# A change to a kernel

A Trainium2 kernel in raw Bass. Each change is traced through the code before it is run; then its result is given, and at the end why.

## The inputs

From the reference program:

~~~python
D_MODEL = 1024
BATCH = 1
SEQ = 256
DEPTH = 2
N_HEADS = 8
QK_NOPE_DIM = 128
QK_ROPE_DIM = 64
QK_DIM = QK_NOPE_DIM + QK_ROPE_DIM
V_HEAD_DIM = 128
Q_LORA_RANK = 384
KV_LORA_RANK = 256
ROPE_THETA = 10000.0
Q_BLOCK = 128
POOL_WINDOWS = (2, 4, 8, 16)
N_POOL_GROUPS = 4
POOL_GROUP_DIM = 128
POOL_DIM = N_POOL_GROUPS * POOL_GROUP_DIM
N_BRANCHES = 2
IN_DIM = POOL_DIM + Q_LORA_RANK + KV_LORA_RANK + QK_ROPE_DIM + N_BRANCHES * D_MODEL
SPLIT_POINTS = (POOL_DIM,
                POOL_DIM + Q_LORA_RANK,
                POOL_DIM + Q_LORA_RANK + KV_LORA_RANK,
                POOL_DIM + Q_LORA_RANK + KV_LORA_RANK + QK_ROPE_DIM)
D_FF = 2816
NORM_EPS = 1e-6
kernel_name = "macaron_gated_pool_mla_trunk"
_drawn_inputs = setup_inputs
def setup_inputs(seed: int = 0) -> dict:
    key = jax.random.key(seed)
    ks = jax.random.split(key, 24)
    f32 = jnp.float32
    def w(k, shape, fan_in):
        return jax.random.normal(k, shape, f32) * (fan_in ** -0.5)
    def gain(k, shape):
        return 1.0 + 0.02 * jax.random.normal(k, shape, f32)
    L, D = DEPTH, D_MODEL
    offsets = jax.random.randint(ks[1], (BATCH, 1), 0, 4096, dtype=jnp.int32)
    positions = offsets + jnp.arange(SEQ, dtype=jnp.int32)[None, :]
    return {
        "x": jax.random.normal(ks[0], (BATCH, SEQ, D), f32),
        "positions": positions,
        "norm_ffn1": gain(ks[2], (L, D)),
        "ffn1_up": w(ks[3], (L, D, 2 * D_FF), D),
        "ffn1_down": w(ks[4], (L, D_FF, D), D_FF),
        "norm_mix": gain(ks[5], (L, D)),
        "w_in": w(ks[6], (L, D, IN_DIM), D),
        "b_gate": 0.02 * jax.random.normal(ks[7], (L, N_BRANCHES * D), f32),
        "pool_maps": w(ks[8], (L, N_POOL_GROUPS, POOL_GROUP_DIM, POOL_GROUP_DIM), POOL_GROUP_DIM),
        "pool_scale": 1.0 + 0.1 * jax.random.normal(ks[9], (L, POOL_DIM), f32),
        "w_pool_proj": w(ks[10], (L, POOL_DIM, D), POOL_DIM),
        "q_latent_norm": gain(ks[11], (L, Q_LORA_RANK)),
        "w_uq": w(ks[12], (L, Q_LORA_RANK, N_HEADS * QK_DIM), Q_LORA_RANK),
        "kv_latent_norm": gain(ks[13], (L, KV_LORA_RANK)),
        "w_ukv": w(ks[14], (L, KV_LORA_RANK, N_HEADS * (QK_NOPE_DIM + V_HEAD_DIM)), KV_LORA_RANK),
        "w_attn_proj": w(ks[15], (L, N_HEADS * V_HEAD_DIM, D), N_HEADS * V_HEAD_DIM),
        "w_out": w(ks[16], (L, D, D), D),
        "norm_ffn2": gain(ks[17], (L, D)),
        "ffn2_up": w(ks[18], (L, D, 2 * D_FF), D),
        "ffn2_down": w(ks[19], (L, D_FF, D), D_FF),
        "final_norm": gain(ks[20], (D,)),
    }
def setup_inputs(seed=0):
    import zlib
    import numpy as np
    out = dict(_drawn_inputs(seed))
    spreads = {}
    factors = {'norm_ffn1': 4.667,
     'norm_mix': 4.07,
     'b_gate': 8.0,
     'q_latent_norm': 8.0,
     'kv_latent_norm': 8.0,
     'norm_ffn2': 5.67,
     'final_norm': 2.956}
    for name, (base, spread) in spreads.items():
        noise = np.random.default_rng([zlib.crc32(name.encode()), seed]).standard_normal(out[name].shape)
        drawn = base * np.exp(spread * noise) if base else spread * noise
        out[name] = __import__('jax').numpy.asarray(drawn.astype(out[name].dtype))
    for name, factor in factors.items():
        out[name] = (out[name] * factor).astype(out[name].dtype)
    return out
~~~

## The kernel

This version passes the check below. Parts that the changes do not touch are left out, as marked.

~~~python
import numpy as np
from contextlib import ExitStack
import concourse.bass as bass
from concourse import mybir
F32 = mybir.dt.float32
F32R = mybir.dt.float32r
I32 = mybir.dt.int32
ACT = mybir.ActivationFunctionType
ALU = mybir.AluOpType
AX = mybir.AxisListType
P = 128
S, D, DEPTH = 256, 1024, 2
TB = S // P
KD = D // P
HEADS, NOPE, ROPE, VD = 8, 128, 64, 128
QK = NOPE + ROPE
QR, KVR = 384, 256
# ... lines 18 to 24 left out
SCALE = float(QK) ** -0.5
# ... lines 26 to 30 left out
WARM = 24
RING = 3
N512 = 512
# ... lines 34 to 39 stand in the diff
M_PP = M_PAIR + 2 * PAIRS
M_AP = M_PP + 2
M_WO = M_AP + 4
# ... lines 43 to 47 left out
assert GROUPS % RING == 0 and FFN2_0 % RING == 0 and FFN_GROUPS % RING == 0
ROUND = 1.5 * 2.0 ** 23
TWO_PI = (6.28125, float(np.float32(0.0019350051879882812)), 3.0199159819344e-07)
# ... lines 51 to 58 stand in the diff
def shape_constants():
    ident = np.eye(P, dtype=np.float32)
    causal = np.where(np.arange(P)[:, None] >= np.arange(P)[None, :], 0.0, MASKED).astype(np.float32)
    t = np.arange(S)
    window = np.zeros((S, PG, S), np.float32)
    inv_count = np.zeros((PG, S), np.float32)
    for g, w in enumerate(WINDOWS):
        inside = (t[:, None] <= t[None, :]) & (t[:, None] > t[None, :] - w)
        count = np.minimum(t + 1, w)
        window[:, g] = inside - np.eye(S) * count[None, :]
        inv_count[g] = np.float32(1.0) / count.astype(np.float32)
    window = np.concatenate([window[:P].reshape(P, -1), window[P:, :, P:].reshape(P, -1)], axis=1)
    half = ROPE // 2
    freq = np.float32(THETA) ** (-np.arange(0, ROPE, 2, dtype=np.float32) / np.float32(ROPE))
    freq = freq.astype(np.float32)
# ... lines 74 to 80 stand in the diff
    rotary = np.stack([np.concatenate([a, b], axis=1) for a, b in
                       ((freq_f, freq_t), (phase_f, phase_t), (sign_f, sign_t))], axis=1)
    return {
        "c_ident": ident, "c_causal": causal, "c_window": window.astype(np.float32),
        "c_inv_count": np.ascontiguousarray(inv_count[None, :, :RAMP]), "c_rotary": rotary.astype(np.float32),
    }
class Event:
    def __init__(self, sem, per_layer, first=0):
        self.sem, self.per_layer, self.first = sem, per_layer, first
    def upto(self, layer, n):
        return layer * self.per_layer + (n + self.first)
def trunk(nc, x_in, positions, gains, ffn1_up, ffn1_down, w_in, b_gate, pool_maps, pool_scale,
          w_pool_proj, q_latent_norm, w_uq, kv_latent_norm, w_ukv, w_attn_proj, w_out,
          ffn2_up, ffn2_down, c_ident, c_causal, c_window, c_inv_count, c_rotary, out):
    with ExitStack() as ctx:
        def sb(name, shape, dt=F32):
            return ctx.enter_context(nc.sbuf_tensor(name, shape, dt))
        def sem(name):
            return ctx.enter_context(nc.semaphore(name))
        def event(name, per_layer, first=0):
            return Event(sem(name), per_layer, first)
        x = sb("x", [P, TB, D])
        xs = sb("xs", [P, TB, D])
        raw = sb("raw", [P, RING, GROUP])
        w_hi = sb("w_hi", [P, RING, GROUP], F32R)
        w_lo = sb("w_lo", [P, RING, GROUP], F32R)
        xT = sb("xT", [P, 2, KD, S], F32R)
        pair1 = sb("pair1", [P, 2, KD, S], F32R)
        small_T = sb("small_T", [P, 2, 4 * S], F32R)
        latT = sb("latT", [P, 2, 3 + 3, S], F32R)
        oT = sb("oT", [P, 2, HEADS, S], F32R)
        xp = sb("xp", [P, 2, PG * S], F32R)
        window = sb("window", [P, PG * (S + P)], F32R)
        gates = sb("gates", [P, TB, 2 * D])
        scores = sb("scores", [P, 2, 3 * S])
        ident = sb("ident", [P, P])
        ident_r = sb("ident_r", [P, P], F32R)
        causal_r = sb("causal_r", [P, P], F32R)
        inv_count = sb("inv_count", [P, PG, RAMP])
        gain = sb("gain", [P, D])
        lat_gain = sb("lat_gain", [P, QR + KVR])
        angle = sb("angle", [P, 2 * S])
        rot = sb("rot", [P, 2 * S])
        pscale = sb("pscale", [P, DEPTH, PG])
        stat = sb("stat", [P, 32])
        psum = ctx.enter_context(nc.psum_tensor("psum", [P, 8, N512], F32))
        silu_sb = scores[:, 0, 0:TB * CH].rearrange("p (t n) -> p t n", t=TB)
        act_sb = scores[:, 1, 0:TB * CH].rearrange("p (t n) -> p t n", t=TB)
# ... lines 129 to 132 left out
        qlat_s = xs[:, 0, 0:TB * QR].rearrange("p (t n) -> p t n", t=TB)
        kvlat_s = xs[:, 1, 0:TB * 3 * P].rearrange("p (t n) -> p t n", t=TB)
        rot_a = xs[:, 1, 3 * S:3 * S + TB * ROPE].rearrange("p (t n) -> p t n", t=TB)
        rot_b = xs[:, 1, 3 * S + TB * ROPE:3 * S + 2 * TB * ROPE].rearrange("p (t n) -> p t n", t=TB)
        qlT, kvT, krT = latT[:, :, 0:3, :], latT[:, :, 3:5, :], latT[:, :, 5, :]
        rot_f = rot[:, 0:S]
        rot_t = rot[:, S:2 * S].rearrange("p (t c n) -> p t c n", t=TB, c=2)
        def pair(p, part):
            buf = (xT, pair1)[p % 2]
            return buf[:, :, 2 * part:2 * part + 2, :]
        NSQ, NMS, NRS = 0, 2, 4
        LSQ, LMS, LRS = 6, 10, 14
# ... lines 145 to 175 left out
        rot_step, rotary_ready = sem("rot_step"), event("rotary_ready", 1)
# ... lines 177 to 197 left out
        krot_step = event("krot_step", 4)
        lat_tr, lat_hi, lat_lo = event("lat_tr", 2 * TB), event("lat_hi", 2 * TB), event("lat_lo", 2 * TB)
        xp_hi, xp_lo = event("xp_hi", TB), event("xp_lo", TB)
        gate_done, gate_biased, gate_sig = event("gate_done", 4), event("gate_biased", 4 * TB), event("gate_sig", 4 * TB)
# ... lines 202 to 208 stand in the diff
        inv_done, prob_done = event("inv_done", PAIRS), event("prob_done", PAIRS)
        prob_tr, prob_hi, prob_lo = event("prob_tr", PAIRS), event("prob_hi", PAIRS), event("prob_lo", PAIRS)
        pv_done, o_hi, o_lo = event("pv_done", PAIRS), event("o_hi", PAIRS), event("o_lo", PAIRS)
# ... lines 212 to 215 left out
        def blk(t):
            return slice(t * P, (t + 1) * P)
        def flat(v, i):
            return v[:, i].rearrange("p a n -> p (a n)")
# ... lines 220 to 228 left out
        def half(h):
            return slice(h * N512, (h + 1) * N512)
        def part_count(p, part):
            return PART_ORDER.index((p, part)) + 1
        def y_ready(eng, L, s, h, t):
# ... lines 234 to 240 left out
            elif t == 0:
# ... lines 242 to 245 left out
            return psum[:, bank, :].rearrange("p (k n) -> p k n", k=4)
        def hid_cols(j):
# ... lines 248 to 253 stand in the diff
            return psum[:, b:b + 2, :].rearrange("p b n -> p (b n)")
        def mix_source(m, L):
# ... lines 256 to 263 left out
            for c, m0 in enumerate((M_G0, M_G1, M_G2, M_G3)):
                if m0 <= m < m0 + 2:
                    return rows(w_in, 4 * (m - m0), 4, C_GATE + c * N512, N512)
            if m == M_MAPS:
                return pool_maps[L].rearrange("g c d -> c g d")
            if m < M_PP:
                p, kv = (m - M_PAIR) // 2, (m - M_PAIR) % 2
                return rows(w_ukv, 0, 2, p * N512, N512) if kv else rows(w_uq, 0, 3, p * 2 * QK, 2 * QK)
            if m < M_AP:
                return rows(w_pool_proj, 0, 4, (m - M_PP) * N512, N512)
            if m < M_WO:
                i = m - M_AP
                return rows(w_attn_proj, 4 * (i // 2), 4, (i % 2) * N512, N512)
            i = m - M_WO
            return rows(w_out, 4 * (i % 2), 4, (i // 2) * N512, N512)
        def split_pieces(m):
            if m is None or m < M_PAIR or m >= M_PP or (m - M_PAIR) % 2:
                n = GROUP
                if m is not None:
                    k, w = {M_Q: (4, QR), M_KV: (4, KVW), M_MAPS: (PG, P)}.get(m if m != 1 and m != 3 else m - 1, (4, N512))
                    if M_PAIR <= m < M_PP:
# ... lines 285 to 299 stand in the diff
            def load(L, q, r, src, dst=None):
                if dst is None:
# ... lines 302 to 338 left out
            for t in range(TB):
                for h in range(2):
                    sp.wait_ge(out_rows[h], t + 1)
                    sp.dma_start(out_v[:, t, half(h)], xs[:, t, half(h)]).then_inc(out_landed, 16)
            sp.wait_ge(out_landed, 16 * TB * 2)
        @block.gpsimd
        def _(pool):
            def broadcast(dst, src, landed):
                return pool.dma_start(dst, src.to_broadcast(list(dst.shape))).then_inc(landed, 16)
            pool.memset(half_neg[:, :], -0.5).then_inc(exponent_set, 1)
            pool.memset(neg_one[:, :], -1.0).then_inc(exponent_set, 1)
            def load_tables():
                pool.wait_ge(first_landed[1][3], 16)
                pool.dma_start(rotary, c_rotary).then_inc(pos_landed, 16)
                pool.dma_start(pos_row_i, positions[0:1, :].to_broadcast([P, S])).then_inc(pos_landed, 16)
# ... lines 354 to 378 left out
            def rotary_angles():
# ... lines 380 to 383 left out
                for t in range(TB):
                    cols = slice(S + t * P, S + (t + 1) * P)
# ... lines 386 to 390 left out
                for unit in (1024.0, 1.0):
                    scalar(turns, angle[:, :], 1.0 / (2 * np.pi * unit), ALU.mult, ROUND, ALU.add)
                    scalar(turns, turns, -ROUND, ALU.add)
                    for c in TWO_PI:
                        scalar(product, turns, -c * unit, ALU.mult)
                        tensor(angle[:, :], product, angle[:, :], ALU.add)
                tensor(angle[:, :], angle[:, :], phase, ALU.add)
                scalar(turns, angle[:, :], PI_LOW, ALU.is_gt, -2 * np.pi, ALU.mult)
                tensor(angle[:, :], angle[:, :], turns, ALU.add)
                scalar(angle[:, :], angle[:, :], PI_LOW, ALU.min, -PI_LOW, ALU.max)
                tensor(angle[:, :], angle[:, :], sign, ALU.mult)
                rot_op(pool.tensor_copy(window[:, :], window_f))
            def normalise(L, p):
                row, st = scores[:, p % 2, :], stat2[:, p % 2, :]
                pool.wait_ge(exp_done.sem, exp_done.upto(L, p + 1))
                pool.tensor_tensor(st[:, 12:16], st[:, 8:12], neg_one[:, :], ALU.pow).then_inc(inv_done.sem, 1)
                pool.wait_ge(inv_done.sem, inv_done.upto(L, p + 1))
                for cols, i, n in ((slice(0, 2 * S), 12, S), (slice(2 * S, 3 * S), 14, P)):
# ... lines 409 to 414 stand in the diff
            def second_half(L, s):
                pool.wait_ge(gain_landed, (L * 3 + s) * 16)
# ... lines 417 to 424 left out
            def rest(L):
                broadcast(lat_gain[:, 0:QR], q_latent_norm[bass.ds(L, 1), :], latg_landed)
                broadcast(lat_gain[:, QR:QR + KVR], kv_latent_norm[bass.ds(L, 1), :], latg_landed)
# ... lines 428 to 433 left out
                for i in range(2):
                    pool.wait_ge(lat_ms.sem, lat_ms.upto(L, i + 1))
                    rs = stat[:, LRS + 2 * i:LRS + 2 * i + 2]
# ... lines 437 to 444 stand in the diff
            def last_rows():
                for t in range(TB):
# ... lines 447 to 449 left out
                    if t == 0:
                        pool.wait_ge(final_x, 3)
                        pool.tensor_tensor(xs[:, 1, half(0)], x[:, 1, half(0)], gain[:, half(0)],
                                           ALU.mult).then_inc(final_gained, 1)
# ... lines 454 to 470 left out
        def _(act):
# ... lines 472 to 478 left out
            def first_split(a, k):
                act.wait_ge(first_landed[a][k], 16)
                piece = slice(k * N512, (k + 1) * N512)
                act.activation(w_hi[:, a, piece], raw[:, a, piece],
                               ACT.Copy).then_inc(first_hi if k < 3 else w_hi_done.sem, 1)
# ... lines 484 to 489 left out
            def high(L, after, n, dst, src, done):
                act.wait_ge(after.sem, after.upto(L, n))
                act.activation(dst, src, ACT.Copy).then_inc(done.sem, 1)
# ... lines 493 to 516 left out
            def ffn(L, f):
# ... lines 518 to 534 left out
                elif L < DEPTH - 1:
                    split(L + 1, 0, 0, None, 1)
                hidden(L, f, j)
            def operands(L, p, which):
# ... lines 539 to 550 stand in the diff
                act.wait_ge(bias_done.sem, bias_done.upto(L, p + 1))
                for i, (cols, bank) in enumerate(zip(ROWS, (6, 6, 7, 7))):
                    n = cols.stop - cols.start
                    src = psum[:, bank, (i % 2) * n:(i % 2 + 1) * n]
                    last = act.activation(row[:, cols], src, ACT.Exp, scale=SCALE,
                                          bias=st[:, 4 + i:5 + i], accum_out=st[:, 8 + i:9 + i])
                last.then_inc(exp_done.sem, 1)
            def probs(L, p):
                high(L, prob_tr, p + 1, small_T[:, 0, 0:3 * S], banks(0)[:, 0:3 * S], prob_hi)
            def heads_out(L, p):
                high(L, pv_done, p + 1, flat(oT[:, :, 2 * p:2 * p + 2, :], 0), psum[:, 0, :], o_hi)
            def gate(L, c):
                for t in range(TB):
                    g = gates[:, t, c * N512:(c + 1) * N512]
# ... lines 565 to 574 left out
            def latent(L, i):
                for t in range(TB):
                    high(L, lat_tr, 2 * i + t + 1, latT[:, 0, 3 * i:3 * i + 3, blk(t)],
                         psum[:, (4, 2)[i] + t, 0:3 * P].rearrange("p (k n) -> p k n", k=3), lat_hi)
            def mixer(L):
# ... lines 580 to 586 left out
                for t in range(TB):
                    products(act, L, xp_done, 0, t, MIX0 + M_POOL + 1)
                    act.activation(xpt[:, 0, t, :], psum[:, 6 + t, :], ACT.Copy, scale=rstd(t)).then_inc(xp_hi.sem, 1)
                split_mix(L, 8)
                act.wait_ge(rot_step, ROT_STEPS)
                act.activation(rot[:, :], angle[:, :], ACT.Sin).then_inc(rotary_ready.sem, 1)
                split_mix(L, 9)
                gate(L, 0)
                latent(L, 0)
                split_mix(L, 10)
                split_mix(L, 11)
                gate(L, 1)
                latent(L, 1)
                high(L, pool_scaled, 1, flat(poolT, 0), tmp, pool_hi)
# ... lines 601 to 604 left out
                high(L, pool_scaled, 2, flat(mixT, 0), tmp, pool_hi)
                split_mix(L, 15)
                split_mix(L, 16)
                split_mix(L, 17)
# ... lines 609 to 636 stand in the diff
                probs(L, 2)
                split_mix(L, 26)
# ... lines 639 to 657 left out
            for h in range(2):
                act.dma_start(x[:, 0, half(h)], x_in[0, blk(0), half(h)]).then_inc(x_landed[h][0], 16)
                act.dma_start(gain[:, half(h)], gains[0:1, half(h)].to_broadcast([P, N512])).then_inc(gain0_landed[h], 16)
                act.dma_start(x[:, 1, half(h)], x_in[0, blk(1), half(h)]).then_inc(x_landed[h][1], 16)
# ... lines 662 to 703 left out
            act.activation(xs[:, 1, half(0)], xs[:, 1, half(0)], ACT.Copy, scale=rstd(1)).then_inc(out_rows[0], 1)
        @block.vector
        def _(dve):
            def mul_add(dst, a, c, b):
                return dve.scalar_tensor_tensor(out=dst, in0=a, scalar=c, in1=b, op0=ALU.mult, op1=ALU.add)
            def times(dst, a, b):
                return dve.tensor_tensor(dst, a, b, ALU.mult)
# ... lines 711 to 725 left out
            def update(L, s, h, t):
                y_ready(dve, L, s, h, t)
                bank = 2 * t + h
                mul_add(x[:, t, half(h)], psum[:, bank, :], 1.0 if s == 2 else 0.5,
                        x[:, t, half(h)]).then_inc(x_ready.sem, 1)
# ... lines 731 to 733 left out
            def gained(t):
                times(xs[:, t, half(0)], x[:, t, half(0)], gain[:, half(0)]).then_inc(normed[0].sem, 1)
            def mean_squares(L, s):
                for t in range(TB):
                    dve.wait_ge(sq_done.sem, sq_done.upto(L, TB * s + t + 1))
                    dve.tensor_scalar(stat[:, NMS + t:NMS + t + 1], stat[:, NSQ + t:NSQ + t + 1], 1.0 / D, EPS,
                                      ALU.mult, ALU.add).then_inc(ms_done.sem, 1)
# ... lines 741 to 803 left out
            def last_rows():
                dve.wait_ge(gain_landed, DEPTH * 3 * 16)
                for t in range(TB):
                    for h in range(2):
# ... lines 808 to 812 left out
                        mul_add(x[:, t, half(h)], psum[:, 2 * t + h, :], 0.5, x[:, t, half(h)]).then_inc(final_x, 1)
# ... lines 814 to 820 left out
            def final_mean(t):
                part, ms = stat[:, LMS + t:LMS + t + 1], stat[:, NMS + t:NMS + t + 1]
                dve.wait_ge(final_sq, 2 * t + 2)
                dve.tensor_scalar(part, stat[:, LSQ + 2 * t:LSQ + 2 * t + 1], 1.0 / D, EPS,
                                  ALU.mult, ALU.add).then_inc(final_part, 1)
                dve.wait_ge(final_part, t + 1)
                mul_add(ms, stat[:, LSQ + 2 * t + 1:LSQ + 2 * t + 2], 1.0 / D, part).then_inc(final_ms, 1)
            def final_scale(t, h):
                dve.wait_ge(final_rstd, t + 1)
                dve.scalar_tensor_tensor(out=xs[:, t, half(h)], in0=x[:, t, half(h)], scalar=rstd(t),
                                         in1=gain[:, half(h)], op0=ALU.mult, op1=ALU.mult).then_inc(out_rows[h], 1)
# ... lines 832 to 845 left out
            def hidden_product(L, f, j):
                for t in range(TB):
                    n = (f * NCH + j) * TB + t + 1
                    dve.wait_ge(silu_done.sem, silu_done.upto(L, n))
                    dve.scalar_tensor_tensor(out=act_sb[:, t, :], in0=psum[:, GU_BANK + t, CH:2 * CH], scalar=rstd(t),
                                             in1=silu_sb[:, t, :], op0=ALU.mult, op1=ALU.mult).then_inc(act_done.sem, 1)
# ... lines 852 to 880 left out
            def latent_norm(L, i):
# ... lines 882 to 884 left out
                for t in range(TB):
                    c = LRS + 2 * i + t
                    last = dve.scalar_tensor_tensor(out=dst[:, t, 0:n], in0=psum[:, bank + t, 0:n],
                                                    scalar=stat[:, c:c + 1], in1=lat_gain[:, g0:g0 + n],
                                                    op0=ALU.mult, op1=ALU.mult)
                last.then_inc(lat_normed.sem, 1)
            def latent_mean_squares(L, i):
                n = (QR, KVR)[i]
                dve.wait_ge(lat_sq.sem, lat_sq.upto(L, 2 * i + 2))
                dve.tensor_scalar(stat[:, LMS + 2 * i:LMS + 2 * i + 2], stat[:, LSQ + 2 * i:LSQ + 2 * i + 2],
                                  1.0 / n, EPS, ALU.mult, ALU.add).then_inc(lat_ms.sem, 1)
            def rotate_key(L):
                h = ROPE // 2
                k = kvlat_s[:, :, KVR:KVR + ROPE]
                for t in range(TB):
                    last = dve.tensor_scalar(k[:, t, :], psum[:, 2 + t, KVR:KVR + ROPE], rstd(t), None, ALU.mult)
                last.then_inc(krot_step.sem, 1)
                dve.wait_ge(krot_step.sem, krot_step.upto(L, 1))
                dve.wait_ge(rotary_ready.sem, rotary_ready.upto(L, 1))
                times(rot_a, k, rot_t[:, :, 0, :])
# ... lines 905 to 913 stand in the diff
                        psum[:, (4, 2)[i] + t, 0:3 * P].rearrange("p (k n) -> p k n", k=3),
                        latT[:, 0, 3 * i:3 * i + 3, blk(t)], lat_lo)
            def pool_scale_rows(L, i):
                products(dve, L, pool_done, 0, i, MIX0 + M_MAPS)
                src = banks(6)
                if i == 0:
                    sums, means = (v.rearrange("p (g n) -> p g n", g=PG) for v in (src, tmp))
                    times(means[:, :, 0:RAMP], sums[:, :, 0:RAMP], inv_count[:, :, :])
                    last = times(means[:, :, RAMP:], sums[:, :, RAMP:],
                                 inv_count[:, :, RAMP - 1:RAMP].to_broadcast([P, PG, S - RAMP]))
                else:
                    scale = pscale[:, bass.ds(L, 1), :].rearrange("p l g -> p (l g)")
                    last = dve.tensor_tensor(tmp.rearrange("p (g n) -> p g n", g=PG),
                                             src.rearrange("p (g n) -> p g n", g=PG),
                                             scale.unsqueeze(2).to_broadcast([P, PG, S]), ALU.mult)
                last.then_inc(pool_scaled.sem, 1)
            def pool_low(L, i):
                dst = (poolT, mixT)[i]
                low(L, pool_hi, i + 1, flat(dst, 1), tmp, flat(dst, 0), pool_lo)
            def operands(L, p, which):
# ... lines 934 to 942 stand in the diff
                two = lambda v: v.rearrange("p (h n) -> p h n", h=2)
                dve.wait_ge(score_done.sem, score_done.upto(L, p + 1))
# ... lines 945 to 947 left out
                dve.tensor_scalar(st[:, 4:8], st[:, 0:4], -SCALE, None, ALU.mult).then_inc(bias_done.sem, 1)
            def probs(L, p):
                low(L, prob_hi, p + 1, small_T[:, 1, 0:3 * S], banks(0)[:, 0:3 * S], small_T[:, 0, 0:3 * S], prob_lo)
            def heads_out(L, p):
                o = oT[:, :, 2 * p:2 * p + 2, :]
                low(L, o_hi, p + 1, flat(o, 1), psum[:, 0, :], flat(o, 0), o_lo)
            def gate_a(L, n):
                for t in range(TB):
                    g = gates[:, t, n * N512:(n + 1) * N512]
                    products(dve, L, a_done, n, t, MIX0 + M_PP + n)
                    times(g, g, psum[:, 2 + 2 * n + t, :]).then_inc(a_gated.sem, 1)
            def gate_b(L, n):
                for t in range(TB):
                    cols = slice(n * N512, (n + 1) * N512)
# ... lines 962 to 965 left out
                    dve.tensor_tensor(xs[:, t, cols], xs[:, t, cols], gates[:, t, cols], ALU.add).then_inc(merged.sem, 1)
# ... lines 967 to 969 left out
            def mixer(L):
# ... lines 971 to 1001 left out
                pool_low(L, 1)
                split_mix(L, 15)
# ... lines 1004 to 1025 stand in the diff
                split_mix(L, 24)
# ... lines 1027 to 1033 stand in the diff
                probs(L, 2)
                maxima(L, 3)
                split_mix(L, 26)
# ... lines 1037 to 1064 left out
        def _(pe):
# ... lines 1066 to 1069 left out
            def wait(ev, L, n):
                pe.wait_ge(ev.sem, ev.upto(L, n))
            def weights(L, q, r):
                wait(w_lo_done, L, RING * q + r + 1)
# ... lines 1074 to 1082 left out
            def turn_norm(L, s, h, t):
                wait(normed[h], L, normed_count(s, t))
                tiles(psum[:, NORM_T_BANK[h][t], :], xs[:, t, half(h)], 4, norm_tr)
            def turn_merged(L, h, t):
                wait(merged, L, TB * h + t + 1)
                tiles(psum[:, MERGE_T_BANK[h][t], :], xs[:, t, half(h)], 4, mrg_tr)
            def project(w, width, bank, a, stat_T, halves, done=None, before=None, piece=None):
                hi, lo = w
                for t in range(TB):
                    if before is not None:
                        before(t)
                    for k in range(4):
                        if piece is not None and t == 0:
                            piece(k)
                        cols = slice(k * width, (k + 1) * width)
# ... lines 1098 to 1103 left out
            def first_product(L, s, w0, w1, width, bank, done, piece=(None, None)):
                def first_half(t):
                    if t == 1:
                        turn_norm(L, s, 1, 0)
                    wait(norm_lo, L, quarter(s, 0, t))
# ... lines 1109 to 1112 left out
                project(w, width, bank, 1, xT, 2, done, before=lambda t: wait(norm_lo, L, quarter(s, 1, t)), piece=piece[1])
            def turn_hidden(L, f, j):
                for t in range(TB):
                    wait(act_done, L, (f * NCH + j) * TB + t + 1)
# ... lines 1117 to 1120 left out
            def down(L, f, q, r, j, between=None):
                hi, lo = weights(L, q, r)
                at = hid_cols(j).start
                wait(hid_lo, L, f * NCH + j + 1)
                first, final = isinstance(j, int) and j == 0, isinstance(j, int) and j == NCH - 1
                order = [(t, n) for n in range(2) for t in range(TB)] if final and not (f and L == DEPTH - 1) else [(t, n) for t in range(TB) for n in range(2)]
                for i, (t, n) in enumerate(order):
                    if i and between is not None:
                        between(i)
                    for k in range(KCH):
                        cols = slice(k * D + n * N512, k * D + (n + 1) * N512)
# ... lines 1132 to 1138 left out
            def ffn(L, f):
                q0 = f * FFN2_0 // RING
                gu = (GU_BANK, GU_BANK + 1)
                if f == 0 and L == 0:
                    def first_piece(a):
                        def ready(k):
                            if k < 3:
                                pe.wait_ge(first_lo, 3 * a + k + 1)
                            else:
                                wait(w_lo_done, 0, a + 1)
                        return ready
                    first_product(L, 0, lambda: (w_hi[:, 0, :], w_lo[:, 0, :]), lambda: (w_hi[:, 1, :], w_lo[:, 1, :]),
                                  N512, gu, gu_done, piece=(first_piece(0), first_piece(1)))
# ... lines 1152 to 1155 left out
                def chunk(j, between=None):
                    w = weights(L, q0 + j - 1, 2)
                    project(w, N512, gu, 0, xT, 2,
                            before=lambda t: wait(act_done, L, (f * NCH + j - 1) * TB + t + 1))
                    turn_hidden(L, f, j - 1)
                    project(weights(L, q0 + j, 0), N512, gu, 1, xT, 2, gu_done)
# ... lines 1162 to 1173 left out
                    down(L, f, q0 + NCH - 1, 2, NCH - 1)
                else:
# ... lines 1176 to 1190 stand in the diff
                        last.then_inc(part_done.sem, 1)
                last.then_inc(w_used.sem, 1)
            def pair_keys(L, p):
                hi, lo = mix_weights(L, M_PAIR + 2 * p + 1)
                free(L, p, KN)
                for i in range(2):
                    for k in range(2):
                        cols = slice(k * N512 + i * 2 * P, k * N512 + i * 2 * P + P)
                        last = passes(psum[:, 2 + KN, i * S:(i + 1) * S], hi[:, cols], lo[:, cols],
                                      kvT[:, 0, k, :], kvT[:, 1, k, :], first=(k == 0), last=(k == 1))
                last.then_inc(part_done.sem, 1)
                free(L, p, VV)
                def values(w, k):
                    return w[:, k * N512:(k + 1) * N512].rearrange("p (h c n) -> p h c n", h=2, c=2)[:, :, 1, :]
                for t in range(TB):
                    for k in range(2):
                        last = passes(psum[:, 2 + VV, t * S:(t + 1) * S].rearrange("p (h n) -> p h n", h=2),
                                      kvT[:, 0, k, blk(t)], kvT[:, 1, k, blk(t)],
# ... lines 1209 to 1215 stand in the diff
                    wait(pool_scaled, L, 2)
                q, qr, k = pair(p, QN), pair(p, QRO), pair(p, KN)
# ... lines 1218 to 1226 left out
            def turn_probs(L, p):
                wait(prob_done, L, p + 1)
                if p:
                    wait(o_lo, L, p)
# ... lines 1231 to 1237 left out
            def pair_values(L, p):
                wait(prob_lo, L, p + 1)
                wait(part_lo, L, part_count(p, VV))
# ... lines 1241 to 1249 left out
            def latent(L, i):
                bank, src = ((4, qlat_s), (2, kvlat_s))[i]
                wait(lat_normed, L, i + 1)
                if i:
                    wait(krot_step, L, 4)
                for t in range(TB):
                    tiles(psum[:, bank + t, :], src[:, t, :], 3, lat_tr)
            def window_sums(L):
                wait(xp_lo, L, TB)
# ... lines 1259 to 1267 left out
            def pool_mix(L):
                hi, lo = mix_weights(L, M_MAPS)
                wait(pool_lo, L, 1)
# ... lines 1271 to 1275 left out
            def gate(L, c, m):
                def free(t):
                    if c:
                        wait(gate_biased, L, TB * (c - 1) + t + 1)
                project(mix_weights(L, m), N512, (0, 1), 0, xT, 2, before=free)
                project(mix_weights(L, m + 1), N512, (0, 1), 1, xT, 2, gate_done)
            def mixer(L):
# ... lines 1283 to 1291 left out
                wait(rotary_ready, L, 1)
# ... lines 1293 to 1296 left out
                wait(lat_lo, L, 2 * TB)
# ... lines 1298 to 1304 left out
                wait(gate_biased, L, 4 * TB)
# ... lines 1306 to 1308 left out
                pair_values(L, 0)
                pair_keys(L, 3)
# ... lines 1311 to 1317 stand in the diff
                pair_scores(L, 3)
                w = mix_weights(L, M_PP + 1)
                wait(part_lo, L, part_count(3, VV))
                project(w, N512, (4, 5), 0, mixT, 1, a_done, before=lambda t: pair_values(L, 2) if t else None)
                turn_probs(L, 3)
                w = mix_weights(L, M_AP)
                wait(a_gated, L, TB)
                wait(o_lo, L, 2)
                project(w, N512, (2, 3), 0, oT, 2)
                pair_values(L, 3)
                w = mix_weights(L, M_AP + 1)
                wait(a_gated, L, 2 * TB)
                project(w, N512, (4, 5), 0, oT, 2)
                w = mix_weights(L, M_AP + 2)
                wait(o_lo, L, PAIRS)
                project(w, N512, (2, 3), 1, oT, 2, b_done)
                project(mix_weights(L, M_AP + 3), N512, (4, 5), 1, oT, 2, b_done,
                        before=lambda t: turn_merged(L, 0, 0) if t else None)
                turn_merged(L, 0, 1)
                def merged_first(t):
                    if t:
                        turn_merged(L, 1, 0)
                    wait(mrg_lo, L, t + 1)
# ... lines 1341 to 1344 left out
                project(w, N512, (0, 2), 1, xT, 2, y_done, before=lambda t: wait(mrg_lo, L, TB + t + 1))
# ... lines 1346 to 1378 left out
~~~

## The check

Each version is built for the chip and then run in the instruction-level simulator with its race detector on. The run must end, and the outputs must be finite and agree with the reference within bounds. A version can fail by a data race, a semaphore race, a deadlock, NaN or inf, wrong values, a read of memory that it has not written, or a refusal by the build. The simulator fills memory that was never written with NaN and refuses most reads of bytes that still belong to an earlier tile. The race detector takes semaphore waits and drains, with what follows from them, as order. Queue order serves between TensorE's matmuls and transposes, except in the row-tile case below; on another engine it does not order a compute instruction's write after an earlier compute instruction's read, whatever the distance. It also counts as data races, when nothing orders them, two engines on one PSUM bank and 32-partition quadrant, reads included; two matmuls from different row tiles of one tiling mode into one bank and quadrant; and two Pool instructions in which different Q7 cores both read or both write the same 16 partitions, the cores being counted from each operand's start partition. A wait on an engine's compute instruction covers its earlier compute instructions. Most reads of SBUF or PSUM bytes last written under another tensor's name are refused, padding included.

## Change 1, to the kernel above

~~~diff
--- before.py
+++ after.py
@@ -34,6 +34,7 @@
 PAIRS = HEADS // 2
 C_POOL, C_Q, C_KV, C_GATE = 0, POOL, POOL + QR, POOL + QR + KVR + ROPE
 KVW = KVR + ROPE
+QW = 2 * QK
 FFN_GROUPS = 3 * NCH
 M_Q, M_KV, M_POOL, M_G0, M_G1, M_G2, M_MAPS, M_G3 = 0, 2, 4, 6, 8, 10, 12, 13
 M_PAIR = 15
@@ -51,8 +52,8 @@
 PI_LOW = float(np.nextafter(np.float32(np.pi), np.float32(0)))
 ROT_STEPS = 5 + TB + 2 * 8 + 6
 QN, QRO, KN, VV = range(4)
-PART_ORDER = [(p, part) for p in range(2) for part in (QN, QRO, KN, VV)]
-PART_ORDER += [(2, QN), (2, QRO), (2, KN), (3, QN), (3, QRO), (2, VV), (3, KN), (3, VV)]
+PART_ORDER = [(p, part) for p in range(2) for part in (QN, KN, VV, QRO)]
+PART_ORDER += [(2, QN), (2, KN), (2, QRO), (3, QN), (2, VV), (3, KN), (3, QRO), (3, VV)]
 GU_BANK, TR_BANK = 4, 6
 NORM_T_BANK = ((6, 7), (0, 2))
 MERGE_T_BANK = ((6, 7), (3, 1))
@@ -74,7 +75,7 @@
     quarter = np.float32(np.pi / 2)
     freq_f = np.tile(freq, 4)[:, None] * np.ones((1, S), np.float32)
     phase_f = np.repeat([quarter, quarter, 0, 0], half)[:, None] * np.ones((1, S), np.float32)
-    sign_f = np.repeat([1, 1, -1, 1], half)[:, None] * np.ones((1, S), np.float32)
+    sign_f = np.repeat([1, 1, 1, -1], half)[:, None] * np.ones((1, S), np.float32)
     freq_t = np.tile(freq, 4 * TB)[None] * np.ones((P, 1), np.float32)
     phase_t = np.tile(np.repeat([quarter, quarter, 0, 0], half), TB)[None] * np.ones((P, 1), np.float32)
     sign_t = np.tile(np.repeat([1, 1, -1, 1], half), TB)[None] * np.ones((P, 1), np.float32)
@@ -202,7 +203,7 @@
         pool_done, pool_scaled = event("pool_done", 1), event("pool_scaled", 2)
         pool_hi, pool_lo = event("pool_hi", 2), event("pool_lo", 2)
         part_done = event("part_done", 2 * PAIRS)
-        rope_done = event("rope_done", PAIRS)
+        rope_in, rope_done = event("rope_in", PAIRS), event("rope_done", PAIRS)
         part_hi, part_lo = event("part_hi", 4 * PAIRS), event("part_lo", 4 * PAIRS)
         score_done = event("score_done", PAIRS)
         max_done, bias_done, exp_done = event("max_done", PAIRS), event("bias_done", PAIRS), event("exp_done", PAIRS)
@@ -248,6 +249,8 @@
             return slice(KCH * S, 2 * KCH * S) if isinstance(j, int) and j == NCH - 1 else slice(0, KCH * S)
         def gu_group(f, j):
             return f * FFN2_0 + (1 if isinstance(j, int) and j == 0 else 3 * j)
+        def rope_rows(p):
+            return xs[:, p % 2, half(1)]
         def part_products(eng, L, p, part):
             products(eng, L, part_done, 2 * p + part // 2, part % 2, MIX0 + M_PAIR + 2 * p + part // 2)
         def banks(b):
@@ -285,15 +288,12 @@
                         k = 2
                     n = k * w
                 return [(lambda s: s[:, 0:n], lambda s: s[:, 0:n])]
-            def dst(a, b):
-                return lambda s: s[:, 0:3 * N512].rearrange("p (k h n) -> p k h n", k=3, n=P)[:, :, 2:4, a:b]
             def src(a, b):
                 return lambda s: s[:, 0:6 * QK].rearrange("p (k h n) -> p k h n", k=3, h=2)[:, :, :, a:b]
-            h = ROPE // 2
-            return [(lambda s: s[:, 0:3 * N512].rearrange("p (k h n) -> p k h n", k=3, n=P)[:, :, 0:2, :], src(0, NOPE)),
-                    (dst(0, 2 * h), src(NOPE, QK)),
-                    (dst(2 * h, 3 * h), src(NOPE + h, QK)),
-                    (dst(3 * h, 4 * h), src(NOPE, NOPE + h))]
+            def dst(a, n):
+                return lambda s: s[:, 0:3 * QW].rearrange("p (k n) -> p k n", k=3)[:, :, a:a + 2 * n].rearrange(
+                    "p k (h n) -> p k h n", h=2)
+            return [(dst(0, NOPE), src(0, NOPE)), (dst(2 * NOPE, ROPE), src(NOPE, QK))]
         block = ctx.enter_context(nc.Block())
         @block.sync
         def _(sp):
@@ -409,6 +409,11 @@
                     v = row[:, cols].rearrange("p (h n) -> p h n", h=2)
                     last = pool.tensor_tensor(v, v, st[:, i:i + 2].unsqueeze(2).to_broadcast([P, 2, n]), ALU.mult)
                 last.then_inc(prob_done.sem, 1)
+            def rope(L, p):
+                both = rope_rows(p).rearrange("p (h n) -> p h n", h=2)
+                pool.wait_ge(rope_in.sem, rope_in.upto(L, p + 1))
+                pool.tensor_tensor(both, both, rot_f.unsqueeze(1).to_broadcast([P, 2, S]),
+                                   ALU.mult).then_inc(rope_done.sem, 1)
             def gained(h, t):
                 pool.tensor_tensor(xs[:, t, half(h)], x[:, t, half(h)], gain[:, half(h)],
                                    ALU.mult).then_inc(normed[h].sem, 1)
@@ -437,8 +442,14 @@
                     rsqrt(rs, stat[:, LMS + 2 * i:LMS + 2 * i + 2], 2, lat_rstd)
                     pool.wait_ge(lat_rstd.sem, lat_rstd.upto(L, i + 1))
                     pool.tensor_tensor(rs, rs, stat[:, NRS:NRS + TB], ALU.mult).then_inc(lat_scale.sem, 1)
-                for p in range(PAIRS):
-                    normalise(L, p)
+                rope(L, 0)
+                rope(L, 1)
+                normalise(L, 0)
+                rope(L, 2)
+                normalise(L, 1)
+                rope(L, 3)
+                normalise(L, 2)
+                normalise(L, 3)
                 second_half(L, 2)
                 next_gain(L, 2)
                 norm_rsqrt(L, 2)
@@ -539,12 +550,19 @@
                 for part in which:
                     src = psum[:, 2 + part, :]
                     if part == QRO:
-                        high(L, rope_done, p + 1, flat(pair(p, part), 0), src, part_hi)
+                        high(L, rope_done, p + 1, flat(pair(p, part), 0), rope_rows(p), part_hi)
                         continue
                     if part == VV and p >= 2:
                         act.wait_ge(pv_done.sem, pv_done.upto(L, p - 1))
                     part_products(act, L, p, part)
                     act.activation(flat(pair(p, part), 0), src, ACT.Copy).then_inc(part_hi.sem, 1)
+            def rope_copy(L, p):
+                part_products(act, L, p, QRO)
+                for i in range(2):
+                    for r in range(2):
+                        last = act.activation(rope_rows(p)[r * ROPE:(r + 1) * ROPE, i * S:(i + 1) * S],
+                                              psum[i * ROPE:(i + 1) * ROPE, 2 + QRO, 0:S], ACT.Copy)
+                last.then_inc(rope_in.sem, 1)
             def softmax(L, p):
                 row = scores[:, p % 2, :]
                 st = stat2[:, p % 2, :]
@@ -609,28 +627,35 @@
                 gate(L, 3)
                 operands(L, 0, (QN,))
                 act.activation(table_junk[:, :], half_neg[:, 0:1], ACT.Exp)
-                operands(L, 0, (QRO,))
+                rope_copy(L, 0)
                 split_mix(L, 18)
                 operands(L, 0, (KN, VV))
                 split_mix(L, 19)
-                operands(L, 1, (QN, QRO))
+                operands(L, 0, (QRO,))
+                operands(L, 1, (QN,))
+                rope_copy(L, 1)
                 split_mix(L, 20)
                 operands(L, 1, (KN, VV))
                 split_mix(L, 21)
+                operands(L, 1, (QRO,))
                 softmax(L, 0)
                 operands(L, 2, (QN, ))
+                rope_copy(L, 2)
                 split_mix(L, 22)
-                operands(L, 2, (QRO, KN))
+                operands(L, 2, (KN,))
                 probs(L, 0)
                 split_mix(L, 23)
+                operands(L, 2, (QRO,))
                 softmax(L, 1)
-                operands(L, 3, (QN, QRO))
+                operands(L, 3, (QN,))
+                rope_copy(L, 3)
                 operands(L, 2, (VV,))
                 heads_out(L, 0)
                 operands(L, 3, (KN,))
                 split_mix(L, 24)
                 probs(L, 1)
                 split_mix(L, 25)
+                operands(L, 3, (QRO,))
                 softmax(L, 2)
                 operands(L, 3, (VV,))
                 heads_out(L, 1)
@@ -905,9 +930,12 @@
                 times(rot_b[:, :, 0:h], k[:, :, h:], rot_t[:, :, 1, 0:h])
                 times(rot_b[:, :, h:], k[:, :, 0:h], rot_t[:, :, 1, h:]).then_inc(krot_step.sem, 1)
                 dve.wait_ge(krot_step.sem, krot_step.upto(L, 2))
+                dve.tensor_tensor(k, rot_a, rot_b, ALU.add).then_inc(krot_step.sem, 1)
                 for i in range(2):
-                    dve.tensor_tensor(kvlat_s[:, :, KVR + i * ROPE:KVR + (i + 1) * ROPE], rot_a, rot_b,
-                                      ALU.add).then_inc(krot_step.sem, 1)
+                    c = KVR + ROPE + i * h
+                    last = dve.tensor_tensor(kvlat_s[:, :, c:c + h], rot_a[:, :, (1 - i) * h:(2 - i) * h],
+                                             rot_b[:, :, (1 - i) * h:(2 - i) * h], ALU.add)
+                last.then_inc(krot_step.sem, 1)
             def latent(L, i):
                 for t in range(TB):
                     low(L, lat_hi, 2 * i + t + 1, latT[:, 1, 3 * i:3 * i + 3, blk(t)],
@@ -934,9 +962,7 @@
                 for part in which:
                     src = psum[:, 2 + part, :]
                     if part == QRO:
-                        part_products(dve, L, p, part)
-                        both = src.rearrange("p (h n) -> p h n", h=2)
-                        times(both, both, rot_f.unsqueeze(1).to_broadcast([P, 2, S])).then_inc(rope_done.sem, 1)
+                        src = rope_rows(p)
                     low(L, part_hi, part_count(p, part), flat(pair(p, part), 1), src, flat(pair(p, part), 0), part_lo)
             def maxima(L, p):
                 st = stat2[:, p % 2, :]
@@ -1004,22 +1030,25 @@
                 split_mix(L, 16)
                 gate(L, 3)
                 split_mix(L, 17)
-                operands(L, 0, (QN, QRO))
+                operands(L, 0, (QN,))
                 split_mix(L, 18)
                 operands(L, 0, (KN, VV))
                 split_mix(L, 19)
-                operands(L, 1, (QN, QRO))
+                operands(L, 0, (QRO,))
+                operands(L, 1, (QN,))
                 split_mix(L, 20)
                 maxima(L, 0)
                 operands(L, 1, (KN, VV))
                 split_mix(L, 21)
+                operands(L, 1, (QRO,))
                 operands(L, 2, (QN,))
                 split_mix(L, 22)
-                operands(L, 2, (QRO, KN))
+                operands(L, 2, (KN,))
                 probs(L, 0)
                 maxima(L, 1)
                 split_mix(L, 23)
-                operands(L, 3, (QN, QRO))
+                operands(L, 2, (QRO,))
+                operands(L, 3, (QN,))
                 operands(L, 2, (VV,))
                 heads_out(L, 0)
                 operands(L, 3, (KN,))
@@ -1027,7 +1056,7 @@
                 probs(L, 1)
                 maxima(L, 2)
                 split_mix(L, 25)
-                operands(L, 3, (VV,))
+                operands(L, 3, (QRO, VV))
                 heads_out(L, 1)
                 dve.wait_ge(gate_sig.sem, gate_sig.upto(L, 4 * TB))
                 gate_a(L, 0)
@@ -1176,15 +1205,17 @@
                     down(L, f, q0 + NCH - 1, 2, NCH - 1, turn_next)
                     turn_norm(L, 2 * f + 1, 0, 1)
             def free(L, p, part):
-                if p:
+                if p and part == QRO:
+                    wait(rope_in, L, p)
+                elif p:
                     wait(part_lo, L, part_count(p - 1, part))
             def pair_queries(L, p):
                 hi, lo = mix_weights(L, M_PAIR + 2 * p)
-                for part, tile0 in ((QN, 0), (QRO, 2)):
+                for part, tile0, count in ((QN, 0, 2), (QRO, 2, 1)):
                     free(L, p, part)
-                    for i in range(2):
+                    for i in range(count):
                         for k in range(3):
-                            cols = slice(k * N512 + (tile0 + i) * P, k * N512 + (tile0 + i + 1) * P)
+                            cols = slice(k * QW + (tile0 + i) * P, k * QW + (tile0 + i + 1) * P)
                             last = passes(psum[:, 2 + part, i * S:(i + 1) * S], hi[:, cols], lo[:, cols],
                                           qlT[:, 0, k, :], qlT[:, 1, k, :], first=(k == 0), last=(k == 2))
                     if part == QN:
@@ -1209,7 +1240,7 @@
                                       values(hi, k), values(lo, k), first=(k == 0), last=(k == 1))
                 last.then_inc(w_used.sem, 1)
             def pair_scores(L, p):
-                wait(part_lo, L, part_count(p, KN))
+                wait(part_lo, L, part_count(p, QRO))
                 if p:
                     wait(exp_done, L, p)
                 else:
@@ -1311,7 +1342,8 @@
                 turn_probs(L, 1)
                 pair_scores(L, 2)
                 w = mix_weights(L, M_PP)
-                wait(part_lo, L, part_count(3, QRO))
+                wait(part_lo, L, part_count(3, QN))
+                wait(rope_in, L, PAIRS)
                 wait(pool_lo, L, 2)
                 project(w, N512, (2, 3), 0, mixT, 1, a_done, before=lambda t: pair_values(L, 1) if t else None)
                 turn_probs(L, 2)
~~~

### Trace

1. The diff, hunk by hunk.
 - `QW = 2 * QK` = 384, the new k-row width of a split query group.
 - `PART_ORDER` is reordered. It sets the `part_hi`/`part_lo` counts.
 - `sign_f` becomes `[1, 1, 1, -1]`. It reaches `rot_f` only.
 - New event `rope_in`, 4 per layer. `rope_done` moves from DVE to Pool.
 - `rope_rows(p)` = `xs[:, p % 2, 512:1024]`.
 - `split_pieces` for query groups gives two pieces in place of four.
 - Pool gains `rope`, interleaved with `normalise`.
 - ACT gains `rope_copy`, reading bank 3 (2 + QRO).
 - `rotate_key` writes the second copy of the key with its halves exchanged.
 - DVE QRO work becomes only the low part, from `rope_rows`.
 - ACT and DVE mixer orders change.
 - PE: `free`, `pair_queries` (one rope tile), `pair_scores` and the M_PP waits change.

2. Weight layout. A source row k holds head 0 (192) then head 1 (192). `dst(0, NOPE)` takes columns 0:256 of each 384 as h=2, n=128. `dst(2 * NOPE, ROPE)` takes 256:384 as h=2, n=64. PE reads `k * QW + (tile0 + i) * P`: for k=0, columns 0, 128 and 256; for k=2, columns 768, 896 and 1024 up to 1152. The split writes exactly 3*384 = 1152, so nothing unwritten is read. The rope tile is head 0 on partitions 0–63 and head 1 on 64–127. Layout closes.

3. Do the rotation numbers still agree? For i=1, `psum[64:128, 3, 0:S]` goes to `rope_rows` columns 256:512 at rows 0–63 and again at 64–127. For i=0 the source is partitions 0–63. All 128 rows × 512 columns are written. Each head's rows are q1, q2, q1, q2, and the factors are cos, cos, +sin, -sin.
 The needed score is k1(q1 cos − q2 sin) + k2(q2 cos + q1 sin), so rows 64–95 must meet k2 and rows 96–127 must meet k1. In `rotate_key`, i=0 writes 320:352 from `(1 - i) * h:(2 - i) * h` = 32:64, which is k2. i=1 writes 352:384 from 0:32, which is k1. They match. `rot_t` keeps its own sign, and its use is unchanged.

4. `krot_step` counts. Scaling gives 1, the rot products give 2, the new add into `k` gives 3, and the last swapped add gives 4. PE's `wait(krot_step, L, 4)` agrees with `event("krot_step", 4)`. The first of the two swapped adds has no increment, but a wait on the last covers earlier DVE work. The in-place write to `k` follows the wait for 2, so its readers are finished. `rot_a` starts at 768, past `kvlat_s`, so there is no overlap.

5. Does `rope_rows` overwrite live bytes? At p=0 it covers `qlat_s` 512:768; at p=1 it covers `kvlat_s` 512:768, `rot_a` and `rot_b`. ACT's `rope_copy` first takes `part_products`, which follows PE query products. Those use latents that PE transposed from these rows, and matmuls complete in program order by the Trainium skill's TensorE page. `rot_a` and `rot_b` are finished before `krot_step` 4, which PE takes before the key transposes. The position of `latent(L, 1)` on PE is in left-out lines, though `wait(lat_lo, L, 2 * TB)` is printed before the values and last keys.
 The definition of `tmp` is left out. If it lies in `xs`, its last printed read is `pool_low(L, 1)` on DVE, ahead of `split_mix(L, 15)`. PE needs that split's low weights for the first queries, so the read is ordered in that case as well.

6. Reuse of `rope_rows`. `rope_copy(L, 2)` rewrites `xs[:, 0, 512:1024]`. Readers for pair 0 are Pool `rope(0)`, ACT's high copy and DVE's low. ACT queue order alone would not protect its own read. The chain is: ACT `part_hi` → DVE low → `part_lo` 4 → PE `pair_scores(0)` → `score_done` → DVE `maxima(0)` → `bias_done` → ACT `softmax(0)`, which stands before `rope_copy(L, 2)`. For pair 3 the same chain runs through `part_lo` 8 and `softmax(L, 1)`. Both close. Later `gate_b` writes follow PE work that had `part_lo` 15.

7. Orders against `PART_ORDER`. Counts: pair 0 QN 1, KN 2, VV 3, QRO 4; pair 1 the same as 5–8; then (2,QN) 9, (2,KN) 10, (2,QRO) 11, (3,QN) 12, (2,VV) 13, (3,KN) 14, (3,QRO) 15, (3,VV) 16. ACT's `operands` calls run 0QN, 0KN VV, 0QRO, 1QN, 1KN VV, 1QRO, 2QN, 2KN, 2QRO, 3QN, 2VV, 3KN, 3QRO, 3VV. DVE's run identically, ending `(QRO, VV)`. `pair_scores` waits for 4, 8, 11, 15, each at or after that pair's QN and KN. No count is short.

8. Operand buffers. `pair(2, QRO)` shares `xT` with pair 0, and its write is after `softmax(0)` and even `softmax(1)`. `pair(3, ...)` starts after `softmax(1)`, so `score_done` 2 protects pair 1. VV keeps its `pv_done` wait.

9. PSUM bank 3. Could PE write while ACT reads? `free` for QRO at p=1 waits `rope_in` 1, at p=3 waits 3. The M_PP projection into banks 2 and 3 waits `part_lo` 12 and `rope_in` 4. ACT's increment is on the fourth copy and covers the other three. DVE no longer touches bank 3 for QRO. At p=0 its previous holder was the KV latent, covered by `lat_lo`.

10. Pool. `rope` waits `rope_in` p+1, multiplies in place from SBUF, and starts at partition 0 throughout, so each core stays on its own partitions. `rot` was written by ACT ahead of `rope_copy`, so that wait covers it. Next layer's Sin writes `rot` after ACT took `rope_done` 4. GpSimd touches no PSUM. ACT reads PSUM at partitions 0 or 64 and writes fp32 SBUF at 0 or 64; dim 0 steps one row. Legal.

11. Is there a cycle? Pool runs r0, r1, n0, r2, n1, r3, n2, n3. r1 needs `rope_copy(1)`, placed before `softmax(0)` on ACT and needing only queries 1. ACT's QRO(2) needs r2, after n0, which needs `exp_done` 1, already issued by `softmax(0)`. QRO(3) needs r3, after n1, which needs `exp_done` 2, again earlier on ACT. Queries 2 need `part_lo` 5 and `rope_in` 2, both available before `softmax(0)` completes. Queries 3 need 9 and `rope_in` 3, before `probs(0)`.
 Keys 3 need `part_lo` 13, whose VV needs `pv_done` 1; `pair_values(L, 0)` precedes `pair_keys(L, 3)`. `pair_scores(L, 2)` needs 11, ahead of DVE's `operands(L, 3, (QN,))`. `turn_probs(2)` needs `o_lo` 2, after DVE's (3,QRO),(3,VV); these need r3, keys 3, `softmax(2)` and `pv_done` 2 from the M_PP projection, all earlier on PE.

12. Splits: with RING 3, split 22 needs queries 2 consumed, 23 needs keys 2, 24 needs queries 3, 25 needs keys 3. Queries 3 need nothing behind split 24. Keys 3 need (2,VV), which both engines do before split 24. No cycle appears in the printed order.

13. Weighing: no fault was found in layout, sign, counts, bank 3 or slot reuse. Residual doubt lies in the left-out aliases and PE lines. The forecast is a pass.

Verdict before the run: it passes the check (chance of passing: 86 in 100).

### Result

The version passed the check. It also gave the right result on a Trainium2 chip.

## Why change 1 passed

A near version failed with a data race:

~~~text
RaceCondition: Serialization hazard (Pool instruction with Q7 core 4 writing SBUF partitions 64-79 then Pool instruction with Q7 core 0 writing SBUF partitions 64-79): the earlier instruction is Pool instruction #72 and engine Pool is only synchronized with Pool instructions through #70 when the current instruction issues; two Q7 cores both reading, or both writing, the same 16 SBUF partitions at the same time can corrupt data and hang the Pool engine (seen on trn2 hardware). Make the Pool engine wait for the earlier instruction's completion before it issues the current one.
Earlier instruction:
[cut]
~~~

From that version to this one (the hunks that bear on the fault; 5 others are left out):

~~~diff
--- before.py
+++ after.py
@@ -414,11 +411,8 @@
                 last.then_inc(prob_done.sem, 1)
             def rope(L, p):
-                src, dst = rope_source(p), rope_result(p)
-                h0, h1 = slice(0, ROPE), slice(ROPE, P)
+                both = rope_rows(p).rearrange("p (h n) -> p h n", h=2)
                 pool.wait_ge(rope_in.sem, rope_in.upto(L, p + 1))
-                pool.tensor_tensor(dst[h0, 0:S], src[h0, :], rot_f[h0, :], ALU.mult)
-                pool.tensor_tensor(dst[h1, 0:S], src[h0, :], rot_swap[h0, :], ALU.mult)
-                pool.tensor_tensor(dst[h0, S:2 * S], src[h1, :], rot_swap[h1, :], ALU.mult)
-                pool.tensor_tensor(dst[h1, S:2 * S], src[h1, :], rot_f[h1, :], ALU.mult).then_inc(rope_done.sem, 1)
+                pool.tensor_tensor(both, both, rot_f.unsqueeze(1).to_broadcast([P, 2, S]),
+                                   ALU.mult).then_inc(rope_done.sem, 1)
             def gained(h, t):
                 pool.tensor_tensor(xs[:, t, half(h)], x[:, t, half(h)], gain[:, half(h)],
@@ -565,5 +559,9 @@
             def rope_copy(L, p):
                 part_products(act, L, p, QRO)
-                act.activation(rope_source(p), psum[:, 2 + QRO, 0:S], ACT.Copy).then_inc(rope_in.sem, 1)
+                for i in range(2):
+                    for r in range(2):
+                        last = act.activation(rope_rows(p)[r * ROPE:(r + 1) * ROPE, i * S:(i + 1) * S],
+                                              psum[i * ROPE:(i + 1) * ROPE, 2 + QRO, 0:S], ACT.Copy)
+                last.then_inc(rope_in.sem, 1)
             def softmax(L, p):
                 row = scores[:, p % 2, :]
~~~

The place most easily broken is the work around Pool's `rope`: each head's 64 query rows must be placed on both partition halves. The query tile comes out of bank 3 with head 0 on partitions 0–63 and head 1 on 64–127.

Here ACT does the moving: `rope_rows(p)[r * ROPE:(r + 1) * ROPE, i * S:(i + 1) * S]` takes `psum[i * ROPE:(i + 1) * ROPE, 2 + QRO, 0:S]`. Pool then issues one `pool.tensor_tensor(both, both, ...)` whose operands all start at partition 0, so each core keeps its own 16 partitions, as in its neighbours.

The near version moved halves on Pool. Its second product wrote `dst[h1, 0:S]`, so core 0, counted from start 64, wrote partitions 64–79. The message sets that against instruction #72, in which core 4 wrote 64–79, with Pool synchronised only through #70.

A core 4 write at 64–79 fits an output that starts at 0 and spans more than 64 partitions. Outputs of `dst[h0, ...]` stop at 63, so #72 is an instruction outside `rope`. It is likely the second `pool.tensor_tensor(v, v, ...)` of `normalise(L, 0)`, just before `rope(L, 2)`: the wait on `inv_done` there covers only the `pow`, which would be #70, and ACT issues `rope_copy(L, 2)` before it takes `prob_done` in any form. The text is cut, so this is inferred. The rule comes from the message and the check: queue order does not separate two Q7 cores on the same 16 partitions. The wait on `rope_in` did not cover #72.

The chip's right result is a separate observation.

The trace in hindsight. Step 10 decided it: Pool "starts at partition 0 throughout", which is what the near version lacked, though step 13 ranked the reuse of `xs` as riskier.

Step 8 is false in "after `softmax(0)` and even `softmax(1)`": ACT issues `operands(L, 2, (QRO,))` after `split_mix(L, 23)` and before `softmax(L, 1)`. `softmax(0)` alone protects pair 0's buffer, so the conclusion stands.

Recounted and true: columns up to 1152, `krot_step` 4, `part_lo` 4, 8, 11, 15.

Step 5 left open where `tmp` lies, and steps 5 and 9 leaned on left-out PE lines about the KV latent. The pass settles those doubts for the check.

To carry over. When elementwise work moves to Pool, count each operand's Q7 cores from its start partition and compare with the neighbouring Pool instructions; a half-tile starting at partition 64 needs a wait or an explicit drain that covers earlier Pool instructions whose other cores access the same partitions in the same way.
